# A change to a kernel

A Trainium2 kernel in raw Bass. Each change is traced through the code before it is run; then its result is given, and at the end why.

## The inputs

From the reference program:

~~~python
D_MODEL = 2048
BATCH = 1
SEQ = 256
DEPTH = 1
CHUNK = 64
Q_BLOCK = 128
ROPE_THETA = 10000.0
EPS = 1e-6
MIX_WIDTH = D_MODEL
HEAD_DIM = 128
A_WIDTH = MIX_WIDTH // 2
B_WIDTH = MIX_WIDTH - A_WIDTH
A_HEADS = A_WIDTH // HEAD_DIM
B_HEADS = B_WIDTH // HEAD_DIM
IDX_HEADS = 16
IDX_DIM = 64
TOPK_MAX = 256
SPLITS = (A_WIDTH, A_WIDTH, A_WIDTH, A_WIDTH, IDX_HEADS * IDX_DIM, IDX_DIM, IDX_HEADS,
          B_WIDTH, B_WIDTH, B_WIDTH, B_WIDTH)
N_IN = sum(SPLITS)
DEPTH_2 = 2
N_A = DEPTH_2 // 2
N_B = DEPTH_2 - N_A
POOL_WINDOWS = (2, 4, 8, 16)
N_POOL_GROUPS = len(POOL_WINDOWS)
POOL_GROUP = D_MODEL // N_POOL_GROUPS
N_DIFF_HEADS = D_MODEL // 256
DIFF_HEAD_DIM = D_MODEL // N_DIFF_HEADS // 2
V_HEAD_DIM = 2 * DIFF_HEAD_DIM
ROT_DIM = DIFF_HEAD_DIM // 4
ROPE_THETA_2 = 500000.0
D_FF = -(-8 * D_MODEL // (3 * 256)) * 256
_drawn_inputs = setup_inputs
def setup_inputs(seed=0):
    out = dict(first_inputs(seed))
    for name, value in second_inputs(seed + 1).items():
        if name != "x":
            out[name + "_2"] = value
    return out
def setup_inputs(seed=0):
    import zlib
    import numpy as np
    out = dict(_drawn_inputs(seed))
    spreads = {}
    factors = {'norm_g': 6.629,
     'q_norm_g': 8.0,
     'k_norm_g': 8.0,
     'idx_k_norm_g': 8.0,
     'hgrn_lb_logits': 8.0,
     'hgrn_norm_g': 27.035,
     'lambda_k1_2': 200.0,
     'lambda_k2_2': 200.0,
     'norm_mix_pre_2': 8.0,
     'norm_mix_post_2': 8.0,
     'norm_ffn_pre_2': 6.196,
     'norm_ffn_post_2': 8.0,
     'pool_scale_2': 6.328,
     'kv_norm_2': 8.0,
     'subln_gain_2': 38.973,
     'lambda_q1_2': 8.0}
    for name, (base, spread) in spreads.items():
        noise = np.random.default_rng([zlib.crc32(name.encode()), seed]).standard_normal(out[name].shape)
        drawn = base * np.exp(spread * noise) if base else spread * noise
        out[name] = jnp.asarray(drawn.astype(out[name].dtype))
    for name, factor in factors.items():
        out[name] = (out[name] * factor).astype(out[name].dtype)
    return out
~~~

## The kernel

This version passes the check below. Parts that the changes do not touch are left out, as marked.

~~~python
import numpy as np
import concourse.bass as bass
from concourse import mybir
F32 = mybir.dt.float32
F32R = mybir.dt.float32r
I32 = mybir.dt.int32
ALU = mybir.AluOpType
ACT = mybir.ActivationFunctionType
AX = mybir.AxisListType
P = 128
D = 2048
KT = D // P
T = 256
TT = T // P
HALF = 512
GW = 2 * HALF
# ... lines 17 to 19 left out
HEADS, HD = 8, 128
# ... lines 21 to 25 left out
FG = FF // HALF
# ... lines 27 to 34 left out
RING = 5
# ... lines 36 to 64 left out
class Stage:
    def __init__(self, name, groups, slabs, kt, halves, width, tiles, src, lhs, cols=SLAB, gain=None, k0=0):
        self.name, self.groups, self.slabs, self.kt = name, groups, slabs, kt
        self.halves, self.width, self.tiles = halves, width, tiles
        self.src = src
        self.lhs = lhs
        self.cols = cols
# ... lines 72 to 77 left out
def build(nc, t_in, out):
# ... lines 79 to 82 left out
    sem = nc.alloc_semaphore
    RAW0, HI0, X0, A0, G0, S0 = 0, 40, 72, 88, 120, 208
    raw = at("raw", [P, RING, SLAB], RAW0)
    lo = at("lo", [P, RING, SLAB], RAW0, F32R)
# ... lines 87 to 89 left out
    h_parts = at("h", [P, TT, 2, KT, P], A0, F32R)
    h_hi, h_lo = h_parts[:, :, 0], h_parts[:, :, 1]
    m_a = at("m_a", [P, TT, 2 * D], A0)
    gain_a = at("gain_a", [P, D], A0 + 24)
    g_hi = at("g_hi", [P, FT, T], G0, F32R)
    g_lo = at("g_lo", [P, FT, T], G0 + 44, F32R)
    proj = at("proj", [P, 9, TT, SEG], G0)
    I_Q, A_Q, A_K, A_V, A_G, R_F, R_Q, R_I, R_G = 0, 1, 2, 3, 4, 5, 6, 0, 8
# ... lines 98 to 103 stand in the diff
    shift_a, scale_a = at("shift_a", [P, GW], slot(8)), at("scale_a", [P, GW], slot(8) + 4)
    ada_sum = [shift_a, scale_a, tmp1, tmp2, gate[:, 0:GW], gate[:, GW:D]]
    ang = at("ang", [P, 4, TT * 96], X1)
    ada_raw = [at("ada_raw0", [P, SLAB], X0), at("ada_raw1", [P, SLAB], X1), at("ada_raw2", [P, SLAB], slot(8))]
    early_raw = [at(f"early_raw{i}", [P, SLAB], slot(1 + i)) for i in range(4)]
# ... lines 109 to 149 left out
    kv = at("kv", [P, 4, TT, GW], G0)
# ... lines 151 to 155 left out
    ho = at("ho", [P, TT, 2, KT // 2, P], G0 + 32, F32R)
# ... lines 157 to 165 left out
    gcols = at("gcols", [P, 8, KT], S0 + 0.5)
    gated = at("gated", [P, TT, HALF], S0 + 1)
    h_raw = at("h_raw", [P, 4, T], S0 + 1)
# ... lines 169 to 175 left out
    ones = at("ones", [P, P], S0 + 6.5)
    rows2 = at("rows2", [2 * KT, P], S0 + 7)
    rstd, c_col, lb_col = stats[:, 12:14], at("c_col", [P, KT], S0 + 6.3125), at("lb_col", [P, 2 * HEADS], S0 + 6.375)
    gs, sh = at("gs", [P, KT], S0 + 6.4375), at("sh", [P, KT], S0 + 7.5)
# ... lines 180 to 187 left out
    acc = nc.alloc_psum_tensor("acc", [P, 4, HALF], F32)
    wk = nc.alloc_psum_tensor("wk", [P, 4, HALF], F32)
    def wide(w, cols0, s0=0):
        def src(g, s, part):
            k = 2 * (s0 + s) + part
            return w[k * P:(k + 1) * P, cols0[g]:cols0[g] + GW], (part * GW, (part + 1) * GW), None
        return src
    def in_turn(n, col0=0):
        return [col0 + GW * g for g in range(n)]
# ... lines 197 to 206 left out
    def pool_src(g, s, part):
        v = t_in["w_pool_2"][0, 2 * g + s].rearrange("(k p) n -> p k n", p=P)
        return v[:, 2 * part:2 * part + 2, :], (part * 2 * HALF, (part + 1) * 2 * HALF), HALF
    def ffn_src(l):
        vs = [t_in[n][l].rearrange("(s k p) (g n) -> s g p k n", p=P, n=HALF, k=2)
              for n in ("w_ffn_gate_2", "w_ffn_up_2")]
        return lambda g, s, part: (vs[part][s, g], (part * HALF, None), "part")
# ... lines 214 to 217 left out
    def heads_out(k, t):
        return (ho_hi[:, t, k, :], ho_lo[:, t, k, :]) if k < KT // 2 else h(k, t)
    S = Stage
    st_first = S("first", 6, 4, 2, 2, HALF, 2, wide(w_in, FIRST), h)
    st_second = S("second", 6, 4, 2, 2, HALF, 2, wide(w_in, FIRST, 4), h, k0=KT // 2)
    st_small = S("small", 1, 2, 8, 1, SMALL, 1, small_src, h, cols=8 * SMALL)
    st_rest = S("rest", 3, 8, 2, 2, HALF, 2, wide(w_in, REST), h)
    st_out = S("out", 2, 8, 2, 2, HALF, 2, wide(t_in["w_out"][0], in_turn(2)), h)
    st_pool = S("pool", 2, 2, 4, 2, HALF, 2, pool_src, h, gain=N_POOL)
    st_gu = [S(f"gu{l}", FG, 8, 2, 2, HALF, 2, ffn_src(l), h, gain=(N_FFN0, N_FFN1)[l]) for l in range(2)]
    st_down = [S(f"down{l}", 2, FT // 2, 2, 2, HALF, 2, wide(t_in["w_ffn_down_2"][l], in_turn(2)), gt) for l in range(2)]
    st_k = S("k", 2, 8, 2, 2, HALF, 2, wide(t_in["w_kv_2"], in_turn(2)), h, gain=N_KV)
    st_v = S("v", 2, 8, 2, 2, HALF, 2, wide(t_in["w_kv_2"], in_turn(2, D)), h, gain=N_KV)
    st_q = S("q", 2, 8, 2, 2, HALF, 2, wide(t_in["w_q_2"][0], in_turn(2)), h, gain=N_Q)
    st_o = S("o", 2, 8, 2, 2, HALF, 2, wide(t_in["w_o_2"][0], in_turn(2)), heads_out)
# ... lines 233 to 235 left out
    for st in (st_rest, st_out, st_pool, st_gu[0], st_down[0], st_k, st_q, st_v, st_o, st_gu[1], st_down[1]):
        slabs += [(st, g, s) for g in range(st.groups) for s in range(st.slabs)]
    number = {(st.name, g, s): m for m, (st, g, s) in enumerate(slabs)}
    N_SLABS = len(slabs)
# ... lines 240 to 246 stand in the diff
    def ada_until(m):
        gates = sum(t <= m for t in GATE_AT)
        if m == 0:
            return N_RING + 1
        return N_MOD + gates if gates else min(N_START + max(0, 16 * (m - 1) // 18), N_MOD)
    def place(m):
        return N_RING + m
# ... lines 254 to 256 left out
    def ada_slot(a):
        if a < N_START:
            return raw[:, a % RING] if a < N_RING else early_raw[a - N_RING]
        return ada_raw[(a - N_START) % 3] if a < N_MOD else gate_raw[GATE_IN[a - N_MOD]]
    def added(a):
        return 2 * (a - sum(p < a for p in PE_ADA))
    use, done_no = {}, {}
# ... lines 264 to 275 left out
    raw_landed = [sem(f"raw_landed{r}") for r in range(RING)]
    early_landed = [sem(f"early_landed{i}") for i in range(4)]
# ... lines 278 to 280 left out
    ada_added, ada_turned, mod_ready = sem("ada_added"), sem("ada_turned"), sem("mod_ready")
# ... lines 282 to 287 left out
        sem(n) for n in ("consts_in", "rows_in", "gains_in", "x_in", "pos_in", "bc_in", "phase_in"))
    m_gained = sem("m_gained")
    gate_b_in, pool_in, post0_in, diff_in, post1_in = (
        sem(n) for n in ("gate_b_in", "pool_in", "post0_in", "diff_in", "post1_in"))
    vec_step, pool_step = sem("vec_step"), sem("pool_step")
    i_turned, small_turned, ik_squares, ik_turned = (
        sem(n) for n in ("i_turned", "small_turned", "ik_squares", "ik_turned"))
    head_squares, head_turned, heads_scaled, k_scaled, small_out = (
        sem(n) for n in ("head_squares", "head_turned", "heads_scaled", "k_scaled", "small_out"))
    rows_turned, cols_out, c_silu = sem("rows_turned"), sem("cols_out"), sem("c_silu")
    x0_squares, rstd0_ready = sem("x0_squares"), sem("rstd0_ready")
    angles_ready, tables_ready = sem("angles_ready"), sem("tables_ready")
    gate_summed, gate_ready = sem("gate_summed"), sem("gate_ready")
    x_squares, xn_ready, x_ready = sem("x_squares"), sem("xn_ready"), sem("x_ready")
    x_half, x_back = sem("x_half"), sem("x_back")
    m_rstd_ready = sem("m_rstd_ready")
# ... lines 304 to 309 stand in the diff
    stored = sem("stored")
    lb_ready, lb_exp, lb_out, ag_silu = sem("lb_ready"), sem("lb_exp"), sem("lb_out"), sem("ag_silu")
    a_turned, a_out_act, a_out_vec = sem("a_turned"), sem("a_out_act"), sem("a_out_vec")
    i_scored, i_relu, i_summed = sem("i_scored"), sem("i_relu"), sem("i_summed")
    a_scored, a_masked, a_max, a_exp = sem("a_scored"), sem("a_masked"), sem("a_max"), sem("a_exp")
    a_pturned, a_pT, a_summed, a_mixed = sem("a_pturned"), sem("a_pT"), sem("a_summed"), sem("a_mixed")
    r_turned, r_act, r_forget, r_keep, r_log = (
        sem(n) for n in ("r_turned", "r_act", "r_forget", "r_keep", "r_log"))
# ... lines 318 to 330 left out
    turn_no = {"first": 0, "second": 0, "small": 0, "rest": 0, "out": 1, "pool": 2, "gu0": 3, "k": 4, "q": 4, "v": 4,
# ... lines 332 to 336 left out
    def h_done(j):
        return KT + 8 * (j - 1)
# ... lines 339 to 343 left out
    T_LB, T_COLS, T_TURN, T_TABLES, T_GAINS = 5, 20, 21, 23, 25
# ... lines 345 to 351 left out
    K_FILLS, Q_FILLS, SCORES, TURNS, NORMS = 10, 1, 3, 5, 13
    D_VALUES_AT = {11: (0, 1), 12: (2,), 13: (3,)}
    def fills_at(stage, n):
        first = (K_FILLS, Q_FILLS)[stage]
        each = (2, 4)[stage]
        return range(8 * stage + each * (n - first), 8 * stage + each * (n - first + 1)) if 0 <= n - first < 8 // each else ()
    HEAD_BLOCKS = ((0, 0), (1, 0), (1, 1))
    def pool_sum(pool, step, src, dst):
        w = src.shape[-1]
        while w > 1:
            w //= 2
            o = src[:, :, 0:w] if w > 1 else dst.unsqueeze(2)
            step(pool.tensor_tensor(o, src[:, :, 0:w], src[:, :, w:2 * w], ALU.add))
# ... lines 365 to 383 left out
    def ada_part(a, part):
        k, c = 2 * (a % 8) + part, ADA_COLS[a // 8]
        return ada_w[k * P:(k + 1) * P, c:c + GW], ada_slot(a)[:, part * GW:(part + 1) * GW]
    block = nc.Block()
    block.__enter__()
    @block.sync
    def _(sp):
# ... lines 391 to 394 left out
        sp.dma_start(rows2[0:KT, :], t_in["c"][0].rearrange("(k p) -> k p", p=P)).then_inc(rows_in, 16)
        sp.dma_start(rows2[KT:2 * KT, :], t_in["hgrn_lb_logits"].rearrange("a (k p) -> (a k) p", p=P)).then_inc(rows_in, 16)
        def wait_summed(a):
            if a in PE_ADA:
                sp.wait_ge(ada_taken, PE_ADA.index(a) + 1)
            else:
                sp.wait_ge(ada_added, added(a + 1))
        for a in range(N_RING):
            if a >= RING:
                wait_summed(a - RING)
            for part in range(2):
                src, dst = ada_part(a, part)
                sp.dma_start(dst, src).then_inc(raw_landed[a % RING], 16)
        def early(first, last):
            for a in range(first, last):
                for part in range(2):
                    src, dst = ada_part(a, part)
                    sp.dma_start(dst, src).then_inc(early_landed[a - N_RING], 16)
        early(N_RING, N_RING + 1)
        for m in range(N_SLABS):
# ... lines 415 to 418 left out
            if m < RING:
                wait_summed(place(m) - RING)
            else:
                sp.wait_ge(slab_used, m - RING + 1)
            for part in range(2):
# ... lines 424 to 430 left out
                sp.dma_start(dst, src).then_inc(raw_landed[r], 16)
# ... lines 432 to 438 left out
    def _(pe):
        def product(st, g, s, tokens=range(TT), between=None):
# ... lines 441 to 446 left out
            if st is st_small:
                pe.wait_ge(h_ready, k_end)
# ... lines 449 to 458 left out
            for t in tokens:
                if st.lhs is not gt:
                    pe.wait_ge(h_ready, h_needed(st, k_end, t))
                for n in ([s] if st is st_pool else range(st.halves)):
                    b = st.bank(t, n)
                    if m == 0:
                        pe.wait_ge(mod_ready, (1, 2, 4, 4)[b])
# ... lines 466 to 468 left out
                    for kk in range(st.kt):
# ... lines 470 to 473 left out
                        if st is st_pool:
                            k, first, last, a = (2 * g + s) * 4 + kk, kk == 0, kk == 3, kk * HALF
                        else:
                            k, a = st.k(s, kk), (kk * st.halves + n) * st.width
                            first, last = s == 0 and kk == 0, s == st.slabs - 1 and kk == st.kt - 1
                        c = slice(a, a + st.width)
                        l_hi, l_lo = st.lhs(k, t)
                        pe.matmul(o, l_hi, w_hi[:, c], start=first, stop=False)
                        pe.matmul(o, l_hi, w_lo[:, c], start=False, stop=False)
                        mm = pe.matmul(o, l_lo, w_hi[:, c], start=False, stop=last)
# ... lines 484 to 486 left out
                    elif last:
# ... lines 488 to 492 left out
        def turner(j, block_of, ready):
            def turn(i):
                t, q = FILLS_OF[j][i]
                ready(t, q)
                if i >= 4:
                    pe.wait_ge(h_ready, h_done(j) + i - 3)
                for kk in range(4):
                    ins = pe.transpose(wk[:, i % 4, kk * P:(kk + 1) * P], block_of(4 * q + kk, t), ident[:])
                ins.then_inc(turned, 1)
# ... lines 502 to 521 left out
        def turns(turn, first, last):
            def fill():
                for i in range(first, last):
                    turn(i)
            return fill
        def in_pairs(turn, first, last):
            left = list(range(first, last))
# ... lines 529 to 532 left out
        def skewed_end(st, g, between, ahead=2):
            last = range(st.slabs - ahead, st.slabs)
            for s in last:
                product(st, g, s, (0,))
            for s in last:
                product(st, g, s, (1,), between if s == last[-1] else None)
        def skewed_start(st, turn, turned=2):
            product(st, 0, 0, (0,))
            product(st, 0, 1, (0,))
            turns(turn, turned, 4)()
# ... lines 543 to 550 left out
        def xn0_block(k, t):
            return xn0[:, t, k * P:(k + 1) * P]
        pe.wait_ge(consts_in, 16)
        pe.wait_ge(rows_in, 16 * 2)
        pe.transpose(acc[:, 1, 0:2 * KT], rows2[:], ident[0:2 * KT, 0:2 * KT]).then_inc(rows_turned, 1)
        pe.wait_ge(gains_in, 16 * 7)
        pe.transpose(acc[:, 0, 0:P], rows[:], ident[:]).then_inc(rows_turned, 1)
        def ada_columns(block, cols):
            pe.wait_ge(ada_added, added(8 * (block + 1)))
            for k in range(GW // P):
                ins = pe.matmul(cols[:, k:k + 1], ada_sum[block][:, k * P:(k + 1) * P], ones[:, 0:1],
                                start=True, stop=True)
            ins.then_inc(ada_turned, 1)
        def turn_xn(i):
            for kk in range(2):
                for t in range(TT):
# ... lines 567 to 592 stand in the diff
                ins = ada_direct(a, shift_col(f) if a < 8 else scale_col(f), f, f in BANK_FIRST[a < 8] and a in (2, 8))
            ins.then_inc(ada_taken, 1)
# ... lines 595 to 610 stand in the diff
        for b2 in range(4):
            fills.append([proj[:, I_Q, t, (2 * b2 + bb) * P:(2 * b2 + bb + 1) * P] for bb in range(2) for t in range(TT)])
        fills.append([ik2[:, t, :] for t in range(TT)])
        for seg in (A_Q, A_K):
            for hp in range(4):
# ... lines 616 to 707 left out
        def r_sum(i):
            t, quad = i // 2, i % 2
            for c in range(4):
                hd = 4 * quad + c
                o = wk[:, i, c * P:(c + 1) * P]
                pe.matmul(o, r_at[:, t, hd, :], proj[:, R_I, t, hd * HD:(hd + 1) * HD], start=True, stop=False,
                          skip_group_check=True)
                for half in range(2):
# ... lines 716 to 719 left out
                    ins = pe.matmul(wk[half * 64:half * 64 + 64, i, c * P:(c + 1) * P], r_qs[:, hd, tok:tok + 64],
                                    r_st[n - 1][:, hd, :], start=False, stop=True, skip_group_check=True)
            ins.then_inc(r_summed, 1)
        for m in range(N_FRONT):
            product(*slabs[m])
# ... lines 725 to 734 stand in the diff
                    ins = pe.transpose(wk[:, 0, t * P:t * P + SMALL], kiT[0:SMALL, t * P:(t + 1) * P],
                                       ident[0:SMALL, 0:SMALL])
                ins.then_inc(small_turned, 1)
            if m in (T_IFILL, T_IFILL + 1):
                if m == T_IFILL:
                    pe.wait_ge(h_ready, KT)
# ... lines 741 to 795 left out
        def gate_rows(s):
# ... lines 797 to 799 left out
            pe.wait_ge(h_ready, h_done(2))
            for b in range(4):
                pe.matmul(wk[:, b, :], ones[:], gate[:, b * HALF:(b + 1) * HALF], start=True, stop=True
# ... lines 803 to 811 left out
        def pool_turn(i):
            t, q = FILLS_OF[2][i]
            pe.wait_ge(bands_ready, len(POOL_W) * t + q + 1)
            if i >= 4:
                pe.wait_ge(h_ready, h_done(2) + i - 3)
            for kk in range(4):
# ... lines 818 to 820 left out
                else:
                    pe.matmul(wk[:, i % 4, c:c + P], x_block(k, 1), bands[:, q, 1, P:T], start=True, stop=False,
                              skip_group_check=True)
                    ins = pe.matmul(wk[:, i % 4, c:c + BAND_END - P], x_block(k, 0), bands[:, q, 0, P:BAND_END], start=False,
                                    stop=True, skip_group_check=True)
            ins.then_inc(turned, 1)
# ... lines 827 to 877 left out
        def d_fill(i):
# ... lines 879 to 885 left out
            for c, (hd, t) in enumerate([(hd, t) for hd in (2 * hp, 2 * hp + 1) for t in range(TT)]):
                if i < 8:
                    src = kv[:, hd // 8, t, (hd % 8) * HD:(hd % 8 + 1) * HD]
                else:
                    src = q2[:, t, hd * HD:(hd + 1) * HD]
# ... lines 891 to 912 left out
        def d_values(hd):
# ... lines 914 to 917 left out
            if hd >= 4:
                pe.wait_ge(h_ready, h_done(5) + hd - 3)
# ... lines 920 to 957 left out
    @block.scalar
    def _(act):
        made = [0]
        def conv(m):
            st = slabs[m][0]
            r = place(m) % RING
            act.wait_ge(raw_landed[r], 32 * (place(m) // RING + 1))
# ... lines 965 to 967 left out
            w = st.cols // n
            for kk in range(n):
                c, k = slice(kk * w, (kk + 1) * w), gain_k(m, kk)
                scale = 1.0 if st.gain is None else gcols[:, st.gain, k:k + 1]
                ins = act.activation(hi[:, m % HI_SLOTS, c], raw[:, r, c], ACT.Copy, scale=scale)
# ... lines 973 to 986 left out
        def split(j, first, last):
            for i in range(first, last):
                t, q = FILLS_OF[j][i]
                act.wait_ge(turned, 8 * j + i + 1)
                dst = ho_hi if j == 5 and q < 2 else h_hi
                act.activation(dst[:, t, 4 * q:4 * q + 4, :], wk[:, i % 4, :].rearrange("p (k c) -> p k c", k=4), ACT.Copy
                               ).then_inc(h_hi_made, 1)
        def split_first(j, st):
            split(j, 0, 4)
            conv_to(number[st.name, 0, 2])
            split(j, 4, 6)
# ... lines 998 to 1009 stand in the diff
        def squares(j):
            for t in range(TT):
                act.wait_ge(x_ready, 2 * (j - 2) + t + 1)
                act.activation(xn[:, t], x[:, t], ACT.Square, accum_out=stats[:, t:t + 1]).then_inc(x_squares, 1)
        for i, (name, l) in enumerate((("norm_g", 0), ("norm_mix_pre_2", 0), ("norm_ffn_pre_2", 0), ("kv_norm_2", None),
                                       ("norm_mix_pre_2", 1), ("norm_ffn_pre_2", 1))):
            v = t_in[name] if l is None else t_in[name][l]
            act.dma_start(rows[i * KT:(i + 1) * KT, :], v.rearrange("(k p) -> k p", p=P)).then_inc(gains_in, 16)
        act.dma_start(rows[6 * KT:8 * KT, :], t_in["ada_b"][0, 0:2 * D].rearrange("(k p) -> k p", p=P)
# ... lines 1019 to 1022 left out
        act.activation(c_col[:], c_col[:], ACT.Silu).then_inc(c_silu, 1)
        act.wait_ge(x_in, 16 * TT)
        for t in range(TT):
            act.activation(xn0[:, t], x[:, t], ACT.Square, accum_out=stats[:, t:t + 1]).then_inc(x0_squares, 1)
        act.wait_ge(rstd0_ready, 1)
# ... lines 1028 to 1033 stand in the diff
            split_modulated(i)
            conv_to(i)
        split_modulated(3)
        def seg_evac(st, g, seg, func=ACT.Copy):
            for t in range(TT):
                for n in range(2):
                    bank_wait(act, st, g, t, n)
                    act.activation(proj[:, seg, t, n * HALF:(n + 1) * HALF], acc[:, st.bank(t, n), :], func
                                   ).then_inc(acc_free[st.bank(t, n)], 1)
        def small_evac():
            bank_wait(act, st_small, 0, 0, 0)
            act.activation(kiT[0:SMALL, :], acc[0:SMALL, 0, 0:T], ACT.Copy).then_inc(acc_free[0], 1)
        turned_to = [(qiT, 2 * b2) for b2 in range(4)] + [(None, 0)] + [(qT, 2 * hp) for hp in range(4)] + \
                    [(kT, 2 * hp) for hp in range(4)]
        def a_fill_out(i):
# ... lines 1049 to 1051 left out
            act.activation(dst, wk[:, 2 + i % 2, 0:dst.shape[1]], ACT.Copy).then_inc(a_out_act, 1)
        def i_relus(j):
# ... lines 1054 to 1057 left out
            act.activation(relu[:, j % 2, :, 0:nk], wk[:, 0:2, 0:nk], ACT.Relu, scale=IDX_D ** -0.5).then_inc(i_relu, 1)
        def a_exps(j):
# ... lines 1060 to 1062 left out
            for e in range(2):
                act.activation(probs[:, hp, e, 0:nk], probs[:, hp, e, 0:nk], ACT.Exp,
                               bias=nmax[:, 2 * j + e:2 * j + e + 1],
                               accum_out=esum[:, 2 * j + e:2 * j + e + 1]).then_inc(a_exp, 1)
        def a_pts(j):
# ... lines 1068 to 1071 left out
            if t == 0:
                src = wk[:, 2, :].rearrange("p (e k q) -> p e k q", e=2, k=2)[:, :, 0, :]
                dst = probsT[:, hp].rearrange("p (e k) q -> p e k q", e=2)[:, :, 0, :]
            else:
                src = wk[:, 2, :]
                dst = probsT[:, hp].rearrange("p c q -> p (c q)")
            act.activation(dst, src, ACT.Copy).then_inc(a_pT, 1)
# ... lines 1079 to 1083 left out
        def head_sums(seg, t):
            first = 16 * (seg == A_K) + 8 * t
            seg_wait(act, st_second, 1 + (seg == A_K))
            if first:
                act.wait_ge(head_squares, first)
            for hd in range(HEADS):
                act.activation(sq_out[:, hd * HD:(hd + 1) * HD], proj[:, seg, t, hd * HD:(hd + 1) * HD], ACT.Square,
                               accum_out=head_sq[:, first + hd:first + hd + 1]).then_inc(head_squares, 1)
        def k_scale(t):
            act.wait_ge(heads_scaled, 1)
            for hd in range(HEADS):
                v, c = proj[:, A_K, t, hd * HD:(hd + 1) * HD], 16 + 8 * t + hd
                act.activation(v, v, ACT.Copy, scale=head_rstd[:, c:c + 1]).then_inc(k_scaled, 1)
        for m in range(N_FRONT):
            st, g, s = slabs[m]
            if s == st.slabs - 1:
# ... lines 1100 to 1103 left out
                if st is st_rest:
                    if g >= 1:
                        act.wait_ge(a_scored, 8)
                    seg_evac(st, g, REST_SEGS[g], ACT.Silu if g == 2 else ACT.Copy)
# ... lines 1108 to 1116 left out
            if m in (T_TURN, T_TURN + 1):
# ... lines 1118 to 1149 left out
            if m == T_RF + 1:
                act.wait_ge(lb_out, 1)
                act.wait_ge(r_act, 4)
                for hd in range(HEADS):
                    act.activation(r_k[:, hd, :], r_k[:, hd, :], ACT.Identity, bias=lb[:, hd:hd + 1],
                                   scale=omlb[:, hd:hd + 1]).then_inc(r_forget, 1)
# ... lines 1156 to 1168 left out
            if m == T_VALUES + 7:
# ... lines 1170 to 1172 left out
                act.activation(r_e[:], r_e[:], ACT.Exp, scale=-1.0).then_inc(r_exp, 1)
# ... lines 1174 to 1177 left out
            if m == T_RKL:
                act.wait_ge(r_ke_ready, 1)
                for i in range(4):
                    t, quad = i // 2, i % 2
                    act.wait_ge(r_klturned, i + 1)
                    act.activation(r_klT[:, t, 4 * quad:4 * quad + 4, :].rearrange("p a d -> p (a d)"), wk[:, i, :],
                                   ACT.Copy).then_inc(r_klout, 1)
# ... lines 1185 to 1191 left out
        for b in range(4):
            act.wait_ge(gate_summed, b + 1)
            act.activation(gate[:, b * HALF:(b + 1) * HALF], wk[:, b, :], ACT.Copy).then_inc(gate_ready, 1)
# ... lines 1195 to 1277 left out
        def ffn(l):
            st = st_gu[l]
            def evac(g):
                for t in range(TT):
                    bank_wait(act, st, g, t, 0)
                    act.activation(gated[:, t, :], acc[:, st.bank(t, 0), :], ACT.Silu,
                                   scale=rstd[:, t:t + 1]).then_inc(acc_free[st.bank(t, 0)], 1)
# ... lines 1285 to 1306 left out
        def q_evac(g):
            for t in range(TT):
                bank_wait(act, st_q, g, t, 0)
                act.activation(q2[:, t, g * GW:g * GW + HALF], acc[:, st_q.bank(t, 0), :], ACT.Copy,
                               scale=rstd[:, t:t + 1]).then_inc(acc_free[st_q.bank(t, 0)], 1)
        def d_exps(hd):
            for t in range(TT):
                j, nk = 2 * hd + t, (t + 1) * P
                act.wait_ge(d_max, j + 1)
                for e in range(2):
                    act.activation(s2[:, j % 4, e, 0:nk], s2[:, j % 4, e, 0:nk], ACT.Exp,
                                   bias=nmax[:, 2 * j + e:2 * j + e + 1],
# ... lines 1319 to 1327 left out
        def d_fills_out(stage, n):
            for i in fills_at(stage, n):
                if i % 2 == 0:
                    act.wait_ge(d_turned, i + 1)
                    hp = i % 8
                    act.activation((k2T, q2T)[stage][:, 2 * hp:2 * hp + 2, :].rearrange("p a t -> p (a t)"),
                                   wk[:, i % 4, :], ACT.Copy).then_inc(d_out_act, 1)
# ... lines 1335 to 1369 left out
    def _(vec):
        steps = [0]
        made, ada_next = [0], [0]
        def step(ins):
            steps[0] += 1
            ins.then_inc(vec_step, 1)
            vec.wait_ge(vec_step, steps[0])
        def ada(a):
            block, s = a // 8, a % 8
            if a < N_RING:
                vec.wait_ge(raw_landed[a % RING], 32 * (a // RING + 1))
            elif a < N_START:
                vec.wait_ge(early_landed[a - N_RING], 32)
            elif a < N_MOD:
                vec.wait_ge(ada_landed[(a - N_START) % 3], 32 * ((a - N_START) // 3 + 1))
# ... lines 1385 to 1389 left out
            for kk in range(2):
                k = 2 * s + kk
                src, dst = ada_slot(a)[:, kk * GW:(kk + 1) * GW], ada_sum[block]
# ... lines 1393 to 1399 left out
        def ada_to(a):
            while ada_next[0] < a:
                if ada_next[0] not in PE_ADA:
                    ada(ada_next[0])
                ada_next[0] += 1
        def conv(m):
# ... lines 1406 to 1408 left out
            w = st.cols // n
# ... lines 1410 to 1418 left out
        def conv_to(m):
            while made[0] <= min(m, N_SLABS - 1):
                ada_to(ada_until(made[0]))
# ... lines 1422 to 1431 left out
        def rsqrt(y, ss, n, t1, t2):
            step(vec.tensor_scalar(t1, ss, 1.0 / n, EPS, ALU.mult, ALU.add))
            step(vec.tensor_scalar(y.bitcast(I32), t1.bitcast(I32), -0.5, float(0x5F3759DF), ALU.mult, ALU.add))
            for _ in range(3):
                step(vec.tensor_tensor(t2, y, y, ALU.mult))
                step(vec.scalar_tensor_tensor(out=t2, in0=t2, scalar=-0.5, in1=t1, op0=ALU.mult, op1=ALU.mult))
                step(vec.scalar_tensor_tensor(out=y, in0=t2, scalar=1.5, in1=y, op0=ALU.add, op1=ALU.mult))
        def rsqrt_col(y, ss, s, u):
            step(vec.tensor_scalar(s, ss, -0.5 / D, -0.5 * EPS, ALU.mult, ALU.add))
            step(vec.tensor_scalar(y.bitcast(I32), s.bitcast(I32), -0.5, float(0x5F3759DF - 2 ** 30 - 2 ** 22), ALU.mult, ALU.add))
            for _ in range(3):
                step(vec.scalar_tensor_tensor(out=u, in0=y, scalar=s, in1=y, op0=ALU.mult, op1=ALU.mult))
                step(vec.scalar_tensor_tensor(out=y, in0=u, scalar=1.5, in1=y, op0=ALU.add, op1=ALU.mult))
        def split(j, first, last):
            for i in range(first, last):
# ... lines 1447 to 1450 left out
                vec.tensor_tensor(part_lo[:, t, k, :], wk[:, i % 4, :].rearrange("p (k c) -> p k c", k=4), part_hi[:, t, k, :],
                                  ALU.subtract).then_inc(h_ready, 1)
# ... lines 1453 to 1460 left out
        def split_modulated(i):
            vec.wait_ge(h_hi_made, 2 * i + 2)
            k = slice(2 * i, 2 * i + 2)
            vec.tensor_tensor(h_lo[:, :, k, :], h_raw[:, 2 * i % 4:2 * i % 4 + 2].rearrange("p k (t c) -> p t k c", t=TT),
                              h_hi[:, :, k, :], ALU.subtract).then_inc(h_ready, 2)
        def modulation():
            c = slice(8, 16)
            vec.wait_ge(ada_turned, 5)
            step(vec.tensor_tensor(sh[:, c], wk[:, 2, 0:8], gcols[:, B_SHIFT, c], ALU.add))
            vec.wait_ge(ada_turned, 6)
            step(vec.tensor_tensor(gs[:, c], wk[:, 3, 0:8], gcols[:, B_SCALE, c], ALU.add))
            vec.tensor_tensor(gs[:, c], gs[:, c], gcols[:, N_MIX, c], ALU.mult).then_inc(mod_ready, 1)
        def first_scales(signal, first, last):
            vec.wait_ge(ada_turned, signal)
            for k in range(first, last):
                ins = vec.tensor_scalar(gs[:, k:k + 1], acc[:, SCALE_BANK[k // 2], k % 4:k % 4 + 1],
                                        gcols[:, B_SCALE, k:k + 1], gcols[:, N_MIX, k:k + 1], ALU.add, ALU.mult)
            ins.then_inc(mod_ready, (last - first) // 2)
# ... lines 1479 to 1483 left out
        vec.tensor_copy(c_col[:], acc[:, 1, 0:KT]).then_inc(cols_out, 1)
        step(vec.tensor_copy(lb_col[:], acc[:, 1, KT:2 * KT]))
        vec.wait_ge(c_silu, 1)
        ada_to(2)
        vec.wait_ge(rows_turned, 2)
        step(vec.tensor_copy(gcols[:].rearrange("p a k -> p (a k)"), acc[:, 0, 0:P]))
        step(vec.memset(ones[:], 1.0))
        step(vec.tensor_scalar(gcols[:, B_SCALE, :], gcols[:, B_SCALE, :], 1.0, None, ALU.add))
        ada_to(7)
# ... lines 1493 to 1502 stand in the diff
        first_scales(3, 2, 4)
        first_scales(4, 4, 8)
        split_modulated(0)
        for i in (1, 2):
            conv_to(i)
            split_modulated(i)
        split_modulated(3)
        def tables():
            vec.wait_ge(xn_ready, TT)
            vec.wait_ge(pos_in, 16)
            step(vec.tensor_copy(pos_f[:], pos_i[:]))
# ... lines 1514 to 1523 left out
            step(vec.tensor_scalar(A[3], A[2], 1.0 / TWO_PI, MAGIC, ALU.mult, ALU.add))
            step(vec.tensor_scalar(A[3], A[3], MAGIC, None, ALU.subtract))
            for c in (C1, C2, C3):
                step(vec.scalar_tensor_tensor(out=A[2], in0=A[3], scalar=-c, in1=A[2], op0=ALU.mult, op1=ALU.add))
# ... lines 1528 to 1531 left out
            vec.tensor_scalar(A[1], A[3], -1.0, float(np.pi / 2), ALU.mult, ALU.add).then_inc(angles_ready, 1)
# ... lines 1533 to 1539 left out
        def lower():
            vec.wait_ge(lb_exp, 1)
            step(vec.tensor_tensor(omlb, lb_col[:, 0:8], lb_col[:, 8:16], ALU.add))
            step(vec.reciprocal(omlb, omlb))
            step(vec.tensor_tensor(lb, lb_col[:, 0:8], omlb, ALU.mult))
            vec.tensor_scalar(omlb, lb, -1.0, 1.0, ALU.mult, ALU.add).then_inc(lb_out, 1)
# ... lines 1546 to 1551 left out
        def i_sum(j):
# ... lines 1553 to 1555 left out
            for b in range(2):
# ... lines 1557 to 1560 left out
                else:
                    vec.wait_ge(i_summed, 2 * j + b)
                    ins = vec.scalar_tensor_tensor(out=score[:, t, 0:nk], in0=r, scalar=w, in1=score[:, t, 0:nk],
                                                   op0=ALU.mult, op1=ALU.add)
                ins.then_inc(i_summed, 1)
        def top_rounds(t, first, last):
            nk = (t + 1) * P
            if first == 0:
                vec.wait_ge(i_summed, 16 * (t + 1))
                step(vec.memset(score[0:64, t, t * P + 64:nk], NOT_ADMISSIBLE))
            for _ in range(first, last):
# ... lines 1572 to 1574 left out
            if last == NSEL // 8:
                step(vec.tensor_scalar(score[:, t, 0:nk], score[:, t, 0:nk], TAKEN_BELOW, MASKED, ALU.is_ge, ALU.mult))
        def a_mask(j):
# ... lines 1578 to 1582 left out
            for e in range(2):
                c = 8 * t + 2 * hp + e
                ins = vec.scalar_tensor_tensor(out=probs[:, hp, e, 0:nk], in0=wk[:, j % 2, e * T:e * T + nk],
                                               scalar=head_rstd[:, c:c + 1], in1=score[:, t, 0:nk],
                                               op0=ALU.mult, op1=ALU.add)
# ... lines 1588 to 1636 left out
        def rope_index(v, a, b, heads, t, last):
# ... lines 1638 to 1645 left out
            vec.tensor_tensor(v[:, :, 1, :], a[:, :, 1, :], b[:, :, 0, :], ALU.add).then_inc(last, 1)
# ... lines 1647 to 1658 left out
        def rope_heads(seg, t):
# ... lines 1660 to 1666 left out
            vec.tensor_tensor(v, a, b, ALU.add).then_inc(head_turned, 1)
# ... lines 1668 to 1671 left out
        for m in range(N_FRONT):
            st, g, s = slabs[m]
            if st is st_second and s == st.slabs - 1:
                for t in range(TT):
                    for n in range(2):
# ... lines 1677 to 1679 left out
                        vec.tensor_tensor(o, acc[:, b, :], o, ALU.add).then_inc(acc_free[b], 1)
# ... lines 1681 to 1794 left out
        def x_evac(g, t, n):
# ... lines 1796 to 1802 left out
            vec.tensor_tensor(x[:, t, c], x[:, t, c], gated[:, t, :], ALU.add).then_inc(x_piece, 1)
# ... lines 1804 to 1824 left out
        def add_normed(m, t, half):
            c = slice(half * GW, (half + 1) * GW)
            vec.scalar_tensor_tensor(out=x[:, t, c], in0=m[:, t, c], scalar=stats[:, 10 + t:11 + t], in1=x[:, t, c],
                                     op0=ALU.mult, op1=ALU.add).then_inc((x_half, x_ready)[half], 1)
# ... lines 1829 to 1938 left out
        def d_mask(hd):
            for t in range(TT):
# ... lines 1941 to 1944 left out
                vec.scalar_tensor_tensor(out=s2[:, j % 4, :, 0:nk],
# ... lines 1946 to 1948 left out
                                         op0=ALU.mult, op1=ALU.add).then_inc(d_masked, 1)
# ... lines 1950 to 1952 left out
        def d_combine(hd):
# ... lines 1954 to 1958 left out
            for t in range(TT):
# ... lines 1960 to 1963 left out
                vec.scalar_tensor_tensor(out=w2[:, j % 4, 0:nk], in0=s2[:, j % 4, 1, 0:nk], scalar=r1,
                                         in1=w2[:, j % 4, 0:nk], op0=ALU.mult, op1=ALU.add).then_inc(d_combined, 1)
# ... lines 1966 to 1982 left out
        def lam_gains():
            vec.wait_ge(diff_in, 16 * 7)
            step(vec.tensor_tensor(lam4[:, 0:2, :], lam4[:, 0:2, :], lam4[:, 2:4, :], ALU.mult))
            vec.tensor_reduce(lam_s, lam4[:, 0:2, :], AX.X, ALU.add).then_inc(lam_sums, 1)
# ... lines 1987 to 1994 left out
        for n in range(V_STEPS):
# ... lines 1996 to 1999 left out
            if n == 1:
                vec.wait_ge(lam_exp, 1)
                step(vec.tensor_tensor(nlam, lam_e[:, 1:2], lam_e[:, 0:1], ALU.subtract))
                step(vec.tensor_scalar(nlam, nlam, -LAMBDA_INIT, None, ALU.add))
# ... lines 2004 to 2024 left out
    @block.gpsimd
    def _(pool):
        steps = [0]
        def step(ins):
            steps[0] += 1
            ins.then_inc(pool_step, 1)
            pool.wait_ge(pool_step, steps[0])
        pool.wait_ge(xn_ready, TT)
        step(pool.memset(gate[:, 0:GW], 0.0))
        pool.dma_start(gate[0:1, 0:GW], t_in["ada_b"][0:1, 2 * D:2 * D + GW]).then_inc(gate_b_in, 16)
# ... lines 2035 to 2042 left out
        for a in range(N_START, N_MOD):
            if a < N_START + 2:
                pool.wait_ge(early_landed[3], 32)
            elif a == N_START + 2:
# ... lines 2047 to 2049 left out
            for part in range(2):
                src, dst = ada_part(a, part)
                pool.dma_start(dst, src).then_inc(ada_landed[(a - N_START) % 3], 16)
            if a == N_START + 2:
                early_rows()
        def gate_slab(i, sem, value):
            pool.wait_ge(sem, value)
            for part in range(2):
                src, dst = ada_part(N_MOD + i, part)
# ... lines 2059 to 2065 stand in the diff
        gate_slab(10, ada_added, added(N_MOD + 9))
        gate_slab(11, ada_added, added(N_MOD + 10))
        gate_slab(12, ada_added, added(N_MOD + 11))
        gate_slab(13, a_scored, 8)
        pool.wait_ge(r_act, 8)
        pool.memset(r_at[:], 0.0).then_inc(r_at_clear, 1)
        gate_slab(14, ada_added, added(N_MOD + 14))
        gate_slab(15, r_klturned, 4)
# ... lines 2074 to 2076 left out
        pool.wait_ge(h_ready, h_done(2))
# ... lines 2078 to 2082 left out
        for i in range(8):
            t, p = POOL_ORDER[i]
            c = slice(p * HALF, (p + 1) * HALF)
# ... lines 2086 to 2097 left out
        for buf, rotated, st in ((kv, k2_rotated, st_k), (q2, q2_rotated, st_q)):
            for g in range(2):
                seg_wait(pool, st, g)
                for t in range(TT):
                    part = kv[:, g, t, :] if buf is kv else q2[:, t, g * GW:(g + 1) * GW]
# ... lines 2103 to 2111 left out
                    step(pool.tensor_tensor(x2, tm[2], tm[3], ALU.add))
# ... lines 2113 to 2117 left out
    block.__exit__(None, None, None)
# ... lines 2119 to 2136 left out
~~~

## The check

Each version is built for the chip and then run in the instruction-level simulator with its race detector on. The run must end, and the outputs must be finite and agree with the reference within bounds. A version can fail by a data race, a semaphore race, a deadlock, NaN or inf, wrong values, a read of memory that it has not written, or a refusal by the build. The simulator fills memory that was never written with NaN and refuses most reads of bytes that still belong to an earlier tile.

## Change 1, to the kernel above

~~~diff
--- before.py
+++ after.py
@@ -98,6 +98,7 @@
     def slot(i):
         return G0 + 8 * i
     xn0 = at("xn0", [P, TT, D], slot(5))
+    xnT = [xn0[:, i // 2, GW + i % 2 * HALF:GW + (i % 2 + 1) * HALF] for i in range(4)]
     tmp1 = at("tmp1", [P, SEG], G0 + 79)
     tmp2 = at("tmp2", [P, SEG], G0 + 83)
     gate = at("gate", [P, D], slot(7))
@@ -240,7 +241,7 @@
     N_FRONT = number["out", 0, 0]
     ADA_COLS = (0, D, GW, D + GW, 2 * D, 2 * D + GW)
     N_ADA, N_MOD, N_START, N_RING = 48, 32, 16, 12
-    PE_ADA = (2, 5, 8, 11, 13, 15)
+    PE_ADA = (2, 5, 8, 11)
     SCALE_BANK = (0, 1, 2, 2)
     GATE_AT = (21, 22, 23, 24, 25, 27, 29, 30, 47, 49, 52, 54, 55, 66, 68, 72)
     GATE_IN = (1, 3, 2, 1, 3, 2, 3, 2, 0, 4, 0, 4, 0, 3, 3, 0)
@@ -304,6 +305,7 @@
     x_piece = sem("x_piece")
     bands_ready, pool_rstd = sem("bands_ready"), sem("pool_rstd")
     rstd_ready = sem("rstd_ready")
+    xn_parked = sem("xn_parked")
     turned, h_hi_made, h_ready = sem("turned"), sem("h_hi_made"), sem("h_ready")
     g_turned, g_hi_made, g_ready = sem("g_turned"), sem("g_hi_made"), sem("g_ready")
     m_squares = sem("m_squares")
@@ -567,26 +569,23 @@
                     b = (kk * TT + t) * P
                     ins = pe.transpose(wk[:, i % 4, b:b + P], xn0_block(2 * i + kk, t), ident[:])
             return ins
-        def ada_direct(a, cols, f, first=False, last=False):
+        def ada_direct(a, cols, f, first=False):
             for part in range(2):
                 k, b = 2 * (a % 8) + part, part * GW + f * P
                 ins = pe.matmul(cols, ada_slot(a)[:, b:b + P], c_col[:, k:k + 1], start=first and part == 0, stop=False,
                                 skip_group_check=True)
-            if last:
-                ins = pe.matmul(cols, ada_sum[a // 8][:, f * P:(f + 1) * P], ones[:, 0:1], start=False, stop=True,
-                                skip_group_check=True)
             return ins
+        def summed(block, cols, f):
+            return pe.matmul(cols, ada_sum[block][:, f * P:(f + 1) * P], ones[:, 0:1], start=False, stop=True,
+                             skip_group_check=True)
         def shift_col(f):
             return acc[:, 3, f:f + 1]
         def scale_col(f):
             return acc[:, SCALE_BANK[f // 2], f % 4:f % 4 + 1]
         BANK_FIRST = ((0, 2, 4), (0,))
         pe.wait_ge(c_silu, 1)
-        for a in PE_ADA[:-1]:
-            if a < N_RING:
-                pe.wait_ge(raw_landed[a % RING], 32 * (a // RING + 1))
-            else:
-                pe.wait_ge(early_landed[a - N_RING], 32)
+        for a in PE_ADA:
+            pe.wait_ge(raw_landed[a % RING], 32 * (a // RING + 1))
             if a == 8:
                 pe.wait_ge(ada_added, added(4))
             for f in range(8):
@@ -595,16 +594,17 @@
             if a == 8:
                 pe.wait_ge(ada_added, added(8))
                 for f in range(8):
-                    ins = pe.matmul(shift_col(f), ada_sum[0][:, f * P:(f + 1) * P], ones[:, 0:1], start=False, stop=True,
-                                    skip_group_check=True)
+                    ins = summed(0, shift_col(f), f)
                 ins.then_inc(ada_turned, 1)
                 pe.wait_ge(xn_ready, TT)
-                for i in range(4):
+                for i in range(4, 8):
                     turn_xn(i).then_inc(turned, 1)
-        pe.wait_ge(early_landed[N_START - 1 - N_RING], 32)
+        for i in range(4):
+            pe.wait_ge(xn_parked, i + 1)
+            turn_xn(i).then_inc(turned, 1)
         pe.wait_ge(ada_added, added(N_START))
         for f in range(8):
-            ins = ada_direct(N_START - 1, scale_col(f), f, last=True)
+            ins = summed(1, scale_col(f), f)
             if f in (1, 3, 7):
                 ins.then_inc(ada_turned, 1)
         fills = []
@@ -725,10 +725,6 @@
             if m == T_COLS:
                 ada_columns(2, wk[:, 2, 0:8])
                 ada_columns(3, wk[:, 3, 0:8])
-            if m == T_TURN:
-                pe.wait_ge(mod_ready, 5)
-                for i in range(4, 8):
-                    turn_xn(i).then_inc(turned, 1)
             if m == T_IK - 1:
                 seg_wait(pe, st_small, 0)
                 for t in range(TT):
@@ -998,12 +994,15 @@
             conv_to(number[st.name, 0, 3])
             split(j, 6, 8)
         def split_modulated(i):
-            act.wait_ge(turned, i + 1)
+            if i < 4:
+                act.wait_ge(turned, 4 + i + 1)
+            else:
+                act.wait_ge(xn_parked, i - 3)
             act.wait_ge(mod_ready, (1, 2, 4, 4, 5, 5, 5, 5)[i])
             if i >= 2:
                 act.wait_ge(h_ready, 2 * (i - 1))
             for k in (2 * i, 2 * i + 1):
-                src = wk[:, i % 4, (k % 2) * T:(k % 2 + 1) * T]
+                src = (wk[:, i] if i < 4 else xnT[i - 4])[:, (k % 2) * T:(k % 2 + 1) * T]
                 act.activation(h_raw[:, k % 4], src, ACT.Identity, bias=sh[:, k:k + 1], scale=gs[:, k:k + 1])
                 act.activation(h_hi[:, :, k, :], src.rearrange("p (t c) -> p t c", t=TT), ACT.Identity,
                                bias=sh[:, k:k + 1], scale=gs[:, k:k + 1]).then_inc(h_hi_made, 1)
@@ -1028,6 +1027,9 @@
         act.wait_ge(x0_squares, TT)
         for t in range(TT):
             act.activation(xn0[:, t], x[:, t], ACT.Copy, scale=rstd[:, t:t + 1]).then_inc(xn_ready, 1)
+        act.wait_ge(turned, 4)
+        for i in range(4):
+            act.activation(xnT[i], wk[:, i, :], ACT.Copy).then_inc(xn_parked, 1)
         conv_to(0)
         split_modulated(0)
         for i in (1, 2):
@@ -1493,10 +1495,9 @@
         vec.wait_ge(x0_squares, TT)
         rsqrt(rstd[:], stats[:, 0:2], D, stats[:, 4:6], stats[:, 6:8])
         vec.sem_inc(rstd0_ready, 1)
-        ada_to(10)
+        ada_to(13)
         vec.wait_ge(ada_turned, 1)
         step(vec.tensor_tensor(sh[:, 0:8], acc[:, 3, 0:8], gcols[:, B_SHIFT, 0:8], ALU.add))
-        ada_to(13)
         conv_to(0)
         ada_to(N_START)
         first_scales(2, 0, 2)
@@ -2059,7 +2060,7 @@
                 pool.dma_start(dst, src).then_inc(gate_landed[GATE_IN[i]], 16)
         for i, before in enumerate((N_MOD - 3, N_MOD - 2, N_MOD - 1, N_MOD, N_MOD + 1, N_MOD + 2, N_MOD + 4, N_MOD + 5)):
             gate_slab(i, ada_added, added(before + 1))
-        gate_slab(9, turned, 8)
+        gate_slab(9, h_ready, KT)
         gate_slab(8, head_turned, 2 * TT)
         step(pool.memset(gate[:, GW:D], 0.0))
         pool.dma_start(gate[0:1, GW:D], t_in["ada_b"][0:1, 2 * D + GW:3 * D]).then_inc(gate_b_in, 16)
~~~

### Trace

1. Hunks in order.
- `xnT`: four views of `xn0`, each [P,512], in columns 1024–2047 of token tiles 0 and 1.
- `PE_ADA` loses 13 and 15, which alters `added`, `ada_taken` and the vector sums.
- New semaphore `xn_parked`.
- PE: `ada_direct` loses `last`; `summed` is added; `turn_xn(4..7)` goes first and `turn_xn(0..3)` comes after parking; `wk` banks 0–3.
- PE front loop: the turns at `T_TURN` and their `mod_ready` 5 wait go.
- ACT `split_modulated`: new waits and sources; four parking copies.
- Vector: `ada_to(13)` moves ahead of the `sh` add.
- Pool: slab 9 waits on `h_ready` 16 in place of `turned` 8.

2. Does parking destroy blocks still to be turned? `turn_xn(i)` reads `xn0_block(2 * i + kk, t)`. For i=4..7 that is k=8..15, columns 1024–2047; for i=0..3 it is k=0..7, columns 0–1023. `xnT[0]` is t=0, columns 1024–1535; `xnT[3]` is t=1, columns 1536–2047. ACT writes them after `act.wait_ge(turned, 4)`. The first four `turned` increments come from turns 4, 5, 6, 7, so both token tiles' upper halves have been read. The later turns read only the lower half. Disjoint bytes; closed.

3. `wk` banks: turn 4 writes bank 4%4=0, turn 7 bank 3. Parking copy i reads `wk[:, i, :]` and raises `xn_parked` to i+1. PE rewrites bank i with turn i after `xn_parked` reaches i+1. Bank 0 waits for 1, bank 3 for 4, so no bank has a PE write beside an ACT read. While ACT parks, PE's slab 11 writes `acc`, which is other banks.

4. Indices on ACT: i=0 waits `turned` 5, the first of the second batch, and reads bank 0; i=3 waits 8 and reads bank 3. i=4 waits `xn_parked` 1 and reads `xnT[0]`, which holds blocks 8 and 9; i=7 reads `xnT[3]`, blocks 14 and 15. The bank layout is `b = (kk * TT + t) * P`, so the slice `(k % 2) * T` picks block k with tokens in order, and the copy keeps it. All operands are fp32 or F32R and 128 partitions, PSUM to SBUF and SBUF to SBUF on ACT. The Trainium skill's PSUM page allows ScalarE to read PSUM. `turned` still totals 8, so `8 * j + i + 1` in later stages holds.

5. Is `ada` arithmetic still consistent? `added(4)`=2*(4-1)=6, `added(8)`=2*(8-2)=12, `added(16)`=2*(16-4)=24. The vector engine sums slabs 13 and 15 through the branch `early_landed[a - N_RING], 32`, indices 1 and 3. `scale_a` then holds 9, 10, 12–15; PE's direct products give 8 and 11. `summed(1, ...)` after `added(N_START)` adds the rest, so all eight slabs enter once. Slab 11's wait is `raw_landed[1]` at 32*3=96: slabs 1, 6, 11. SP's next use of ring 1 is place 16 (m=4), which waits `ada_taken` 4 for slab 11. The four takes reach 4. Every retained PE slab is below `N_RING`, so dropping the early branch is sound.

6. Accumulation flags: `first` is true at a=2,f=0 for bank 3 and at a=8, f=0,2,4 for banks 0,1,2. Later columns in a bank find clear bits and overwrite, as the Trainium skill's PSUM page describes. a=11 and `summed` accumulate on them. The bank clears at a=8 follow `added(4)`, which the vector engine reaches in `ada_to(7)`, after its copies out of `acc` banks 0 and 1. `ada_turned` remains 1 for shift, 2–4 for scale f=1,3,7, then 5 and 6.

7. Can the start deadlock? Vector: `ada_to(7)`, `rstd0_ready`, then `ada_to(13)`. That needs slabs 7, 9, 10, 12. SP's slab 10 waits `ada_taken` 2, slab 11 waits the sum of slab 6, and slab 12 is issued next by `early(N_RING, N_RING + 1)`. None waits for ACT parking. PE at a=8 waits `added(8)`, met inside `ada_to(13)`, then `xn_ready`, which needs `rstd0_ready` only. ACT gets `turned` 4 and parks; PE finishes 11 and turns 0–3. Vector's `ada_turned` 1 precedes the parking. `ada_to(N_START)` then needs early slabs 13–15, which were required before `mod_ready` in the old order too; their issue lines are left out. No cycle shows.

8. The shift add now comes after slab 12. `sh` is read by ACT only after `mod_ready` ≥ 1, whose increments follow it. PE's first product in bank 3 waits `mod_ready` 4, also after the read of `acc[:, 3, 0:8]`. Closed.

9. The removed `mod_ready` 5 wait protected `wk` banks 2 and 3 while `modulation` reads the columns from `ada_columns`. Which PE writes come next? The `T_IK - 1` transposes to bank 0 follow `st_small`, whose product waits `h_ready` 16. The index fills at `T_IFILL` wait `h_ready, KT`. `h_ready` beyond 8 needs `split_modulated(4)`, which waits `mod_ready` 5. The wait is carried over. At `T_COLS`, m=20, `ada_columns` overwrites bank 2 after `st_first` products that need the first eight `h_ready`; that covers ACT's reads in splits 0–3.

10. `xn0` now lives until split 7. Who overwrites slots 5 and 6? `proj` segments 5 and 6 share them. `st_first` has 24 slabs; its evacuations fall at m=3,7,...,23. Old turns at m=21 read all of both upper halves, so no segment evacuated at m≤19 could lie there. A segment from m=23 may. If ACT evacuates it, that comes after its own `T_TURN` and `T_TURN + 1` work (21, 22), whose waits on `h_ready` 10 and 12 show its reads of `xnT[0]` and `xnT[1]` complete. The split bodies at those slabs and the evacuation lines are left out, so the exact split per slab is not printed.

11. The gate slab in `gate_raw[4]` previously waited `turned` 8. It now waits `h_ready` 16, the eighth vector split, each adding 2. That split waits `h_hi_made` 16, ACT's last read of `xnT[3]`. The earlier ACT read for `h_raw` precedes it in order. The slab is not needed until `GATE_AT[9]`=49, while `h_ready` 16 needs only work around m=22, so Pool does not stall the cycle. Slabs 0–7 follow the release of modulation slabs; their `gate_raw` addresses are left out, but their waits are keyed to `ada_raw` users 29–31 rather than to `turned`.

12. Slot 8 (`scale_a`) is refilled by Pool's slab 18 behind left-out lines. PE's last read of `scale_a` still raises `ada_turned` 4, with counts unchanged, so a wait on that count still closes it. The hidden lines are not judged further.

13. Forecast: the riskiest new access is the parking of transposed blocks over `xn0`'s upper half and its longer lifetime. `act.wait_ge(turned, 4)` closes its start, and `gate_slab(9, h_ready, KT)` closes its end for Pool's refill of `gate_raw[4]`. No fault follows from printed lines; the residual risk sits in the omitted `xn0` reuse and slot 8 waits. A pass is expected.

Verdict before the run: it passes the check (chance of passing: 85 in 100).

### Result

The version passed the check. It also gave the right result on a Trainium2 chip.

## Why change 1 passed

A near version failed with a data race:

~~~text
PsumBankConflict: PSUM bank conflict (core 0): DVE READ(wk) and the earlier Activation READ(wk) both use PSUM bank 4, partitions 0-31, and nothing orders them: the earlier instruction is Activation instruction #22 and engine DVE is only synchronized with Activation instructions through #20.
Prior Instruction I-14370 : ACT Activation out=[dt.float32r@h_53_set+128:[[8192, 128], [4096, 2], [1, 128]]] in=[dt.float32@wk_set+256:[[2048, 128], [1, 256]], dt.float32@sh_153_set+1:[[16, 128], [1, 1]], dt.float32@gs_152_set+1:[[16, 128], [1, 1]], 0] func=ActivationFunctionType.Identity  update:S[h_hi_made]++1
[cut]
~~~

From that version to this one:

~~~diff
--- before.py
+++ after.py
@@ -1004,6 +1004,5 @@
             for k in (2 * i, 2 * i + 1):
                 src = (wk[:, i] if i < 4 else xnT[i - 4])[:, (k % 2) * T:(k % 2 + 1) * T]
-                if i:
-                    act.activation(h_raw[:, k % 4], src, ACT.Identity, bias=sh[:, k:k + 1], scale=gs[:, k:k + 1])
+                act.activation(h_raw[:, k % 4], src, ACT.Identity, bias=sh[:, k:k + 1], scale=gs[:, k:k + 1])
                 act.activation(h_hi[:, :, k, :], src.rearrange("p (t c) -> p t c", t=TT), ACT.Identity,
                                bias=sh[:, k:k + 1], scale=gs[:, k:k + 1]).then_inc(h_hi_made, 1)
@@ -1503,12 +1502,7 @@
         ada_to(N_START)
         first_scales(2, 0, 2)
-        vec.wait_ge(mod_ready, 1)
-        vec.wait_ge(turned, 5)
-        for k in range(2):
-            ins = vec.tensor_scalar(h_raw[:, k], wk[:, 0, k * T:(k + 1) * T], gs[:, k:k + 1], sh[:, k:k + 1], ALU.mult, ALU.add)
-        step(ins)
-        split_modulated(0)
         first_scales(3, 2, 4)
         first_scales(4, 4, 8)
+        split_modulated(0)
         for i in (1, 2):
             conv_to(i)
~~~

The easiest break is `wk` bank sharing around split 0. ACT reads `wk[:, i]` twice for each `k`, once into `h_raw` and once into `h_hi`. The vector engine forms the low part from `h_raw` in SBUF, after `vec.wait_ge(h_hi_made, 2 * i + 2)`, and does not read `wk` in this split.

What keeps it right is the unconditional `act.activation(h_raw[:, k % 4], src, ...)`. The near version put it under `if i:`. Vector then built `h_raw[:, k]` itself from `wk[:, 0, ...]`, after `mod_ready` 1 and `turned` 5. ACT's split 0 waits for the same two values, so both engines were released together with no wait between them.

The message names the earlier access: the `h_hi` activation at `wk` offset 256 with `sh` offset 1, which is `k` = 1. The DVE access is a read of `wk` in the same bank, likely one of the two added `tensor_scalar` instructions.

The deciding rule is in both the message and the Trainium skill's PSUM page: two engines on one bank and quadrant must be ordered, reads included. PE's rewrite of each bank is held separately by `pe.wait_ge(xn_parked, i + 1)`, and parking waits for `turned` 4, when blocks 8–15 are read. The near version on a chip: not run.

The trace in hindsight. The forecast was right. Steps 2 to 4 decided it: all upper-half reads precede parking, and each bank is rewritten only after its copy. Step 3 tested only PE against ACT; the near version's pair, vector against ACT on one `wk` bank, was not tested.

Step 11 is false in "their waits are keyed to `ada_raw` users 29–31": for slabs 0–7 `before` is 29, 30, 31, 32, 33, 34, 36, 37, so that holds for slabs 0–2 only.

Steps 10 to 12 and the end of `xn0`'s life in step 13 rested on left-out lines. The pass shows no race there in the simulator, and the chip run gave the right result.

To carry over. When a change moves who reads a PSUM tile, list every engine that touches that bank, reads included, and find the wait between each pair; two engines released by the same semaphore values are not ordered with each other.
